# A change to a kernel

A Trainium2 kernel in Tile for eight cores. Each change is traced through the code before it is run; then its result is given, and at the end why.

## The inputs

From the reference program:

~~~python
D_MODEL = 1024
BATCH = 1
SEQ = 1024
DEPTH = 1
N_ATTN_HEADS = 8
ATTN_HEAD_DIM = 64
N_KV_GROUPS = 2
Q_LORA_RANK = 256
N_IDX_HEADS = 8
IDX_HEAD_DIM = 64
TOPK_MAX = 256
Q_BLOCK = 128
N_BUCKETS = 32
MAX_DISTANCE = 128
N_REC_HEADS = 4
REC_HEAD_DIM = 128
CHUNK = 64
FFN_HIDDEN = -(-8 * D_MODEL // (3 * 256)) * 256
ATTN_WIDTH = N_ATTN_HEADS * ATTN_HEAD_DIM
KV_WIDTH = N_KV_GROUPS * ATTN_HEAD_DIM
IDX_Q_WIDTH = N_IDX_HEADS * IDX_HEAD_DIM
REC_WIDTH = N_REC_HEADS * REC_HEAD_DIM
IN_SPLITS = [Q_LORA_RANK, KV_WIDTH, KV_WIDTH, IDX_HEAD_DIM, N_IDX_HEADS,
             REC_WIDTH, REC_WIDTH, REC_WIDTH, REC_WIDTH, 2 * D_MODEL]
IN_WIDTH = sum(IN_SPLITS)
IN_POINTS = [int(p) for p in np.cumsum(IN_SPLITS)[:-1]]
EPS = 1e-6
kernel_name = "hybrid_dsa_hgrn2_gated_block"
_drawn_inputs = setup_float32
def setup_float32(seed: int = 0) -> dict:
    key = jax.random.key(0)
    ks = jax.random.split(key, 20)
    f32 = jnp.float32
    def w(k, shape, fan_in):
        return jax.random.normal(k, shape, f32) * (fan_in ** -0.5)
    def gain(k, shape):
        return 1.0 + 0.02 * jax.random.normal(k, shape, f32)
    return {
        "x": jax.random.normal(ks[0], (BATCH, SEQ, D_MODEL), f32),
        "c": jax.random.normal(ks[1], (BATCH, D_MODEL), f32),
        "w_ada": w(ks[2], (DEPTH, D_MODEL, 6 * D_MODEL), D_MODEL),
        "b_ada": 0.02 * jax.random.normal(ks[3], (DEPTH, 6 * D_MODEL), f32),
        "norm1_w": gain(ks[4], (DEPTH, D_MODEL)),
        "w_in": w(ks[5], (DEPTH, D_MODEL, IN_WIDTH), D_MODEL),
        "q_norm_w": gain(ks[6], (DEPTH, Q_LORA_RANK)),
        "w_uq": w(ks[7], (DEPTH, Q_LORA_RANK, ATTN_WIDTH), Q_LORA_RANK),
        "w_uq_idx": w(ks[8], (DEPTH, Q_LORA_RANK, IDX_Q_WIDTH), Q_LORA_RANK),
        "rel_bias": 0.5 * jax.random.normal(ks[9], (N_BUCKETS, N_ATTN_HEADS), f32),
        "lb_logits": 0.5 * jax.random.normal(ks[10], (DEPTH + 1, REC_WIDTH), f32),
        "rec_norm_w": gain(ks[11], (DEPTH, REC_HEAD_DIM)),
        "w_branch_attn": w(ks[12], (DEPTH, ATTN_WIDTH, D_MODEL), ATTN_WIDTH),
        "w_branch_rec": w(ks[13], (DEPTH, REC_WIDTH, D_MODEL), REC_WIDTH),
        "w_out": w(ks[14], (DEPTH, D_MODEL, D_MODEL), D_MODEL),
        "norm2_w": gain(ks[15], (DEPTH, D_MODEL)),
        "w_ffn_gate": w(ks[16], (DEPTH, D_MODEL, FFN_HIDDEN), D_MODEL),
        "w_ffn_up": w(ks[17], (DEPTH, D_MODEL, FFN_HIDDEN), D_MODEL),
        "w_ffn_down": w(ks[18], (DEPTH, FFN_HIDDEN, D_MODEL), FFN_HIDDEN),
        "final_norm_w": gain(ks[19], (D_MODEL,)),
    }
def setup_float32(seed=0):
    import zlib
    import numpy as np
    out = dict(_drawn_inputs(seed))
    spreads = {}
    factors = {'norm1_w': 5.87,
     'q_norm_w': 8.0,
     'lb_logits': 5.801,
     'rec_norm_w': 8.0,
     'norm2_w': 15.811,
     'final_norm_w': 7.777,
     'rel_bias': 6.254}
    for name, (base, spread) in spreads.items():
        noise = np.random.default_rng([zlib.crc32(name.encode()), seed]).standard_normal(out[name].shape)
        drawn = base * np.exp(spread * noise) if base else spread * noise
        out[name] = __import__('jax').numpy.asarray(drawn.astype(out[name].dtype))
    for name, factor in factors.items():
        out[name] = (out[name] * factor).astype(out[name].dtype)
    return out
def setup_inputs():
    return {k: jnp.asarray(v).astype(jnp.bfloat16) for k, v in setup_float32(0).items()}
~~~

## The kernel

This version passes the check below. Parts that the changes do not touch are left out, as marked.

~~~python
import math
import numpy as np
import concourse.bass as bass
from concourse import mybir
from concourse.replica_groups import get_cc_xor_peer_info
BF = mybir.dt.bfloat16
F16 = mybir.dt.float16
F32 = mybir.dt.float32
U8 = mybir.dt.uint8
ALU = mybir.AluOpType
AF = mybir.ActivationFunctionType
AX = mybir.AxisListType
P = 128
NC = 8
D = 1024
EPS = 1e-6
NEG = -1e30
HID = 2816
NBIS = 9
BIG = 2.0 ** 100
GROUPS = [list(range(8))]
LN_SET = "natural_log_exp_and_others"
SILU_SET = "silu_and_others"
LEVELS = [64, 32, 16, 8, 4, 2, 1]
def input_shard_spec():
    return {"x": (None, ("core_a", "core_b", "hbm"), None)}
def t5_bucket_np(n):
    n = np.asarray(n, np.int64)
    nf = np.maximum(n, 1).astype(np.float32)
    large = 16 + (np.log(nf / np.float32(16)) / np.float32(math.log(8.0)) * np.float32(16)).astype(np.int32)
    large = np.minimum(large, 31)
    return np.where(n < 16, n, large)
def host_tables():
# ... lines 34 to 63 left out
    for c in range(NC):
# ... lines 65 to 73 left out
        pc[c, :, 80:88] = np.arange(1, 9)[None, :]
        pc[c, :, 88:96] = np.where(np.arange(8) < 7 - c, -1e28, 0.0)[None, :]
    t["pc"] = pc
    return t
def kernel(tc, ins, outs):
    nc = tc.nc
    V, S, G, T, SP = nc.vector, nc.scalar, nc.gpsimd, nc.tensor, nc.sync
# ... lines 81 to 87 left out
    with ExitStack() as es:
        cp = es.enter_context(tc.sbuf_pool(name="cp", bufs=1))
        wp = es.enter_context(tc.sbuf_pool(name="wp", bufs=8))
        wk = es.enter_context(tc.sbuf_pool(name="wk", bufs=2))
        pb = es.enter_context(tc.psum_pool(name="pb", bufs=4))
        pa = es.enter_context(tc.psum_pool(name="pa", bufs=2))
        ps = es.enter_context(tc.psum_pool(name="ps", bufs=1))
        dr = es.enter_context(tc.tile_pool(name="dr", bufs=1, space=bass.MemoryType.DRAM))
        bulk = []
        gate = None
        PACE = 3
        def ld(dst, src):
            i = SP.dma_start(dst, src)
            if len(bulk) >= PACE:
                tc.add_manual_dep(i.ins, bulk[-PACE].ins.name, mybir.DependencyInfo(mybir.DependencyClass.Sync, mybir.DependencyReason.DATA), reason="pace")
            if gate is not None:
                tc.add_manual_dep(i.ins, gate.ins.name, mybir.DependencyInfo(mybir.DependencyClass.Sync, mybir.DependencyReason.DATA), reason="gate")
            bulk.append(i)
        def after(i, j):
            tc.add_manual_dep(i.ins, j.ins.name, mybir.DependencyInfo(mybir.DependencyClass.NoSync, mybir.DependencyReason.DATA), reason="order")
        class Gated:
            def __init__(self, eng, ref):
                self.eng, self.ref = eng, ref
            def __getattr__(self, name):
                f = getattr(self.eng, name)
                def call(*a, **k):
                    i = f(*a, **k)
                    after(i, self.ref)
                    return i
                return call
        rows = cp.tile([P, P], BF, name="rows")
        V.memset(rows[:], 0.0)
        crow = cp.tile([8, P], BF, name="crow")
        xs = cp.tile([P, D], BF, name="xs")
        S.dma_start(xs[:], ins["x"][0, :, :])
        eye = cp.tile([P, 2, P], F16, name="eye")
# ... lines 124 to 131 left out
        def wchunk(name):
            return wp.tile([P, 4096], BF, name=name, tag="w")
        pid_sp = SP.partition_id()
        pid_v = V.partition_id()
        pidt = cp.tile([P, 8], BF, name="pidt")
# ... lines 137 to 141 left out
        identb = cp.tile([P, P], BF, name="identb")
        V.tensor_copy(identb[:], ident)
        negb = cp.tile([P, P], BF, name="negb")
        V.tensor_scalar(negb[:], ident, NEG, None, op0=ALU.mult)
        win = ins["w_in"][0, :, :].rearrange("(k p) n -> p k n", p=P)
        wqkv = wchunk("wqkv")[:].rearrange("p (k n) -> p k n", k=8)
        wkx = cp.tile([P, 8, 72], BF, name="wkx")
        ld(wqkv[:, :, 256:512], win[:, :, 256:512])
        ld(wkx[:], win[:, :, 512:584])
        wuq = cp.tile([P, 2, 512], BF, name="wuq", tag="WU")
        wui = cp.tile([P, 2, 512], BF, name="wui", tag="WI")
# ... lines 153 to 155 left out
        lbl = cp.tile([1, 2, 512], BF, name="lbl", tag="X2")
        SP.dma_start(lbl[:], ins["lb_logits"][:, :].unsqueeze(0))
        pmone = cp.tile([1, 2, P], BF, name="pmone")
        V.memset(pmone[:, 0], 1.0)
        V.memset(pmone[:, 1], -1.0)
        pc = cp.tile([P, 96], F32, name="pc")
        ld(pc[:], d_pc[bass.ds(pid_sp, 1), :, :].rearrange("a p n -> (a p) n"))
        relb = cp.tile([32, 8], BF, name="relb")
        G.dma_start(relb, ins["rel_bias"][:, :])
        oh = cp.tile([32, 384], F16, name="oh")
        G.dma_start(oh[:], d_oh[:, :])
        def halves(v, src, kk):
            h = kk // 2
            ld(v[:, 0:h], src[:, 0:h])
            ld(v[:, h:kk], src[:, h:kk])
        def wcols(name, src, c0, n):
            v = wchunk(name)[:, 0:8 * n].rearrange("p (k n) -> p k n", k=8)
            halves(v, src[:, :, c0:c0 + n], 8)
            return v
        def wrows(name, src, r0, kk):
            v = wchunk(name)[:, 0:kk * 1024].rearrange("p (k n) -> p k n", k=kk)
            halves(v, src[r0:r0 + P * kk, :].rearrange("(k p) n -> p k n", p=P), kk)
            return v
        cols = cp.tile([P, 80], F32, name="cols")
        colc = ps.tile([P, 8], BF, name="colc", tag="fil")
        T.transpose(colc[:], crow[:], identb[0:8, 0:8])
        ccol = cp.tile([P, 8], F32, name="ccol")
        V.tensor_copy(ccol[:], colc[:])
        cs = cp.tile([P, 8], F32, name="cs")
        V.tensor_scalar(cs[:], ccol[:], -44.0, None, op0=ALU.max)
        S.activation(cs[:], cs[:], AF.Exp, scale=-1.0)
        S.activation(cs[:], cs[:], AF.Ln, bias=1.0)
        S.activation(cs[:], cs[:], AF.Exp, scale=-1.0)
        V.tensor_mul(cs[:], cs[:], ccol[:])
        cact = cp.tile([P, 8, 2], F16, name="cact")
        V.tensor_copy(cact[:, :, 0], cs[:])
        V.tensor_tensor(cact[:, :, 1], cs[:], cact[:, :, 0], op=ALU.subtract)
        def gather(every, mine, stream):
            with tc.collective(replica_groups=GROUPS, shared_outs=[every[:]], sems=1, stream=stream) as cc:
                (recv,) = cc.sems
                cc.remote_dma_broadcast_einops(every[:], mine[:], remote_sem=recv, repeat="R p f -> S p R f")
                cc.wait_inc(recv, 16, acquire=[every[:]])
        rot = cp.tile([P, 16, 3, P], F16, name="rot", tag="R")
        wkd = cp.tile([P, 8, 2, 64], BF, name="wkd")
        msk = cp.tile([P, D], F32, name="msk", tag="A")
        G.iota(msk[:], [[1, D]], base=0, channel_multiplier=0, allow_small_or_imprecise_dtypes=True)
        pmA = ps.tile([P, 2, 2], F32, name="pmA", tag="sm")
# ... lines 203 to 205 left out
        mmA = cp.tile([P, 2], F32, name="mmA")
        mmA_i = V.tensor_reduce(mmA[:], pmA[:], axis=AX.X, op=ALU.add)
        modA = cp.tile([P, 8, 2], F32, name="modA")
# ... lines 209 to 213 left out
        def gather_mod(both, ref):
            mine = cp.tile([P, 4], F32, name="mineB")
            mine_i = G.tensor_tensor(mine[:], both[:, :, 0], both[:, :, 1], op=ALU.add)
            after(mine_i, ref)
            every = cp.tile([P, 8, 4], F32, name="modB")
            gather(every, mine[:], "B")
            return every, mine_i
        colp = ps.tile([P, P], BF, name="colp", tag="sm")
        T.transpose(colp[:], rows[:], identb[:])
        cols_i = V.tensor_copy(cols[:], colp[:, 0:80])
        def warm(n, pool, tag, ref):
            w = pool.tile([P, 512], F32, name="warm", tag=tag)
            for _ in range(n):
                after(T.matmul(w[:], lhsT=identb[:], rhs=xs[:, 0:512], start=True, stop=True), ref)
        warm(3, pb, "big", pmA_i)
        epst = cp.tile([P, 2], F32, name="epst")
        V.memset(epst[:, 0:1], EPS)
        V.memset(epst[:, 1:2], 0.5 * math.log(D))
        def rstd_of(ssum, n, name, width=1):
            r = cp.tile([P, width], F32, name=name)
            S.activation(r[:], ssum, AF.Ln, scale=1.0 / n, bias=epst[:, 0:1])
            S.activation(r[:], r[:], AF.Exp, scale=-0.5)
            return r
        def rstd_sum(part, last, name):
            r = cp.tile([P, 1], F32, name=name)
            S.activation(r[:], last, AF.Ln, bias=part)
            S.activation(r[:], r[:], AF.Exp, scale=-0.5, bias=epst[:, 1:2])
            return r
        junk = cp.tile([P, D], BF, name="junk")
        ss1 = cp.tile([P, 1], F32, name="ss1")
        S.activation(junk[:], xs[:], AF.Square, accum_out=ss1[:])
        r1 = rstd_of(ss1[:], D, "r1")
        dg1 = cp.tile([P, P], F16, name="dg1", tag="DG")
        after(cols_i, V.tensor_scalar(dg1[:], ident, r1[:], None, op0=ALU.mult))
        tlast = [None]
        def transT(name, src, dg):
            out = [None] * 8
            for g, (k0, k1) in enumerate(((5, 8), (0, 4), (4, 5))):
                t = (ps if g == 2 else pa).tile([P, k1 - k0, P], F32, name=f"{name}{g}", tag="fil" if g == 2 else "acc")
                for k in range(k0, k1):
                    tlast[0] = T.matmul(t[:, k - k0, :], lhsT=src[:, k * P:(k + 1) * P], rhs=dg, start=True, stop=True)
                    out[k] = t[:, k - k0, :]
            return out
        xnT = transT("xnT", xs, dg1[:])
        mA = cp.tile([P, 16], F32, name="mA")
# ... lines 259 to 261 left out
        a1 = cp.tile([P, 8], F32, name="a1")
        V.scalar_tensor_tensor(a1[:], mA[:, 8:16], 1.0, cols[:, 8:16], op0=ALU.add, op1=ALU.mult)
        KO = (5, 0, 6, 1, 7, 2, 3, 4)
        def modT(name, src, a, b):
            t0 = cp.tile([P, 5, P], F16, name=name + "a", tag="Ha")
            t1 = cp.tile([P, 3, P], F16, name=name + "b", tag="Hb")
            out = []
            for k in range(8):
                t = (t0 if k < 5 else t1)[:, k % 5, :]
                out.append(t)
            for k in KO:
                if k < 5:
                    vi = V.tensor_scalar(out[k], src[k], a[:, k:k + 1], b[:, k:k + 1], op0=ALU.mult, op1=ALU.add)
                else:
                    i = S.activation(out[k], src[k], AF.Identity, bias=b[:, k:k + 1], scale=a[:, k:k + 1])
            return out, i, vi
        hT, _, hT_i = modT("hT", xnT, a1, mA)
        def projT(out, w, c0, n, src=hT, nk=8):
            for k in KO:
                T.matmul(out, lhsT=w[:, k, c0:c0 + n], rhs=src[k], start=(k == KO[0]), stop=(k == KO[-1]))
        wuih = cp.tile([P, 2, 512], F16, name="wuih")
        wuqh = cp.tile([P, 2, 512], F16, name="wuqh")
        for w, wh in ((wui, wuih), (wuq, wuqh)):
            for k in range(2):
                i = V.tensor_scalar(wh[:, k, :], w[:, k, :], cols[:, 72 + k:73 + k], None, op0=ALU.mult)
                after(i, hT_i)
        kv_mine = cp.tile([P, 3, P], F16, name="kv_mine")
        kv_all = cp.tile([P, 8, 384], F16, name="kv_all", tag="U")
        warm(2, pb, "big", tlast[0])
        pk = pa.tile([P, 3, P], F32, name="pk", tag="acc")
# ... lines 292 to 298 left out
        ET = mybir.EngineType
        man = tc.manual_schedule(engines={ET.PE, ET.Activation, ET.DVE})
        man.__enter__()
        pq = pa.tile([P, 264], F32, name="pq", tag="acc")
# ... lines 303 to 307 left out
        lbp = ps.tile([P, 512], F32, name="lbp", tag="sm")
        for a in range(2):
            T.matmul(lbp[:], lhsT=pmone[:, a], rhs=lbl[:, a], start=(a == 0), stop=(a == 1))
        pbv = ps.tile([8, 384], F32, name="pbv", tag="fil")
        T.matmul(pbv[:], lhsT=relb, rhs=oh[:], start=True, stop=True)
        cqn = cp.tile([P, 256], F16, name="cqn")
        cqn_i = V.tensor_copy(cqn[:], pq[:, 0:256])
        ssq = cp.tile([P, 1], F32, name="ssq")
        S.activation(junk[:, 0:256], pq[:, 0:256], AF.Square, accum_out=ssq[:])
        bv = cp.tile([8, 384], F16, name="bv")
        S.copy(bv[:], pbv[:])
        wi = cp.tile([P, 8], F32, name="wi")
        V.tensor_copy(wi[:], pq[:, 256:264])
        wab = cp.tile([P, 8], F32, name="wab")
        wmx = cp.tile([P, 1], F32, name="wmx")
        sgn = cp.tile([P, 8], F32, name="sgn")
        V.tensor_scalar(sgn[:], wi[:], 0.0, 2.0, op0=ALU.is_ge, op1=ALU.mult)
        V.tensor_scalar(sgn[:], sgn[:], -1.0, None, op0=ALU.add)
        cqT_p = pa.tile([P, 2, P], F16, name="cqT_p", tag="acc")
        for k in range(2):
            T.transpose(cqT_p[:, k, :], cqn[:, k * P:(k + 1) * P], ident)
        cqT = cp.tile([P, 2, P], F16, name="cqT")
        cqT_i = V.tensor_copy(cqT[:], cqT_p[:])
        rq_ = rstd_of(ssq[:], 256, "rq_")
        c44 = cp.tile([P, 1], F32, name="c44")
        G.memset(c44[:], 44.0)
        lbb = cp.tile([P, 2, 512], F32, name="lbb", tag="LB")
        lb, lb1 = lbb[:, 0, :], lbb[:, 1, :]
        def nat(w, name, tag, pool=ps):
            p = pool.tile([P, 512], F32, name=name, tag=tag)
            for k in range(8):
                T.matmul(p[:], lhsT=hT[k], rhs=w[:, k, :], start=(k == 0), stop=(k == 7))
            return p
        def sigm1(out, src):
            S.activation(out, src, AF.Relu, bias=c44[:])
        def sigm2(out):
            S.activation(out, out, AF.Exp, scale=-1.0, bias=c44[:])
            S.activation(out, out, AF.Ln, bias=1.0)
            S.activation(out, out, AF.Exp, scale=-1.0)
        def sigm_ops(out, src):
            return [lambda: sigm1(out, src),
                    lambda: S.activation(out, out, AF.Exp, scale=-1.0, bias=c44[:]),
                    lambda: S.activation(out, out, AF.Ln, bias=1.0),
                    lambda: S.activation(out, out, AF.Exp, scale=-1.0)]
        lbs = sigm_ops(lb, lbp[:])
        lbs[0]()
        lbs[1]()
        V.tensor_mul(wab[:], wi[:], sgn[:])
        dsg = cp.tile([P, 8, P], F16, name="dsg")
        def dsg_op(h):
            return (G if h % 2 else V).tensor_scalar(dsg[:, h, :], ident, sgn[:, h:h + 1], None, op0=ALU.mult)
        dsg_op(0)
        V.tensor_reduce(wmx[:], wab[:], axis=AX.X, op=ALU.max)
        dsg_op(2)
        V.tensor_scalar(wmx[:], wmx[:], 8.0, 1e-30, op0=ALU.mult, op1=ALU.max)
        dsg_op(4)
        V.reciprocal(wmx[:], wmx[:])
        dsg_op(6)
        rq8 = cp.tile([P, 1], F32, name="rq8")
        V.tensor_scalar(rq8[:], rq_[:], 0.125, None, op0=ALU.mult)
        V.tensor_scalar(wab[:], wab[:], wmx[:], rq_[:], op0=ALU.mult, op1=ALU.mult)
        for h in (1, 3, 5, 7):
            dsg_i = dsg_op(h)
        warm(1, pb, "big", hT_i)
        pqi = pa.tile([P, 8, 64], F32, name="pqi", tag="acc")
        for k in range(2):
            T.matmul(pqi[:].rearrange("p a b -> p (a b)"), lhsT=cqT[:, k, :], rhs=wuih[:, k, :], start=(k == 0), stop=(k == 1))
        pqn = pb.tile([P, 512], F32, name="pqn", tag="big")
        for k in range(2):
            T.matmul(pqn[:], lhsT=cqT[:, k, :], rhs=wuqh[:, k, :], start=(k == 0), stop=(k == 1))
        prf = ps.tile([P, 512], F32, name="prf", tag="fil")
        for k in range(3):
            T.matmul(prf[:], lhsT=hT[k], rhs=wrf[:, k, :], start=(k == 0), stop=False)
        qis = cp.tile([P, 8, 64], F16, name="qis")
        V.tensor_tensor(qis[:], pqi[:], wab[:].unsqueeze(2).to_broadcast([P, 8, 64]), op=ALU.mult)
        qn = cp.tile([P, 4, 2, 64], F16, name="qn", tag="WH")
        S.activation(qn[:].rearrange("p b g d -> p g b d"), pqn[:].rearrange("p (g b d) -> p g b d", g=2, b=4), AF.Copy, scale=rq8[:])
        lbs[2]()
        lbs[3]()
        qiT_p = pa.tile([P, 4, P], F16, name="qiT_p", tag="acc")
# ... lines 388 to 390 left out
        qT_p = ps.tile([P, 4, P], F16, name="qT_p", tag="sm")
        for b in range(4):
            T.transpose(qT_p[:, b, :], qn[:, b].rearrange("p g d -> p (g d)"), ident)
        qT = cp.tile([P, 2, 4, P], F16, name="qT")
        after(G.memset(qT[64:128, 0], 0.0), dsg_i)
        after(G.memset(qT[0:64, 1], 0.0), dsg_i)
        qiT = cp.tile([P, 4, P], F16, name="qiT")
# ... lines 398 to 400 left out
        bvd = dr.tile([8, 384], F16, name="bvd")
        after(G.dma_start(bvd[:], bv[:]), dsg_i)
        nb = cp.tile([P, 8, 256], F16, name="nb")
        src = bvd[:]
        G.dma_start(nb[:], bass.AP(tensor=src.tensor, offset=src.offset, ap=[[1, P], [384, 8], [1, 256]]))
        kva = kv_all[:].rearrange("p r (a b) -> p r a b", a=3)
        rot_i = V.tensor_copy(rot[:, bass.ds(7 - pid_v, 8), 2, :], kva[:, :, 2, :])
        V.tensor_copy(rot[:, bass.ds(7 - pid_v, 8), 0:2, :], kva[:, :, 0:2, :])
        gate = cqn_i
        cmat = cp.tile([P, 9, P], F16, name="cmat")
# ... lines 411 to 413 left out
        mlev = cp.tile([P, 8, 32], U8, name="mlev")
# ... lines 415 to 422 left out
        fg = cp.tile([P, 512], F32, name="fg", tag="F2")
        Pm = cp.tile([P, 4, P], F16, name="Pm")
        Pc = cp.tile([P, 4, 32], F16, name="Pc")
        after(G.memset(Pm[:], 0.0), dsg_i)
        after(G.memset(Pc[:], 0.0), dsg_i)
        mk0 = Gated(G, dsg_i)
        mk0.tensor_scalar(msk[:], msk[:], -1e-7, None, op0=ALU.mult)
        mk3 = msk[:].rearrange("p (s k) -> p s k", s=8)
        mk0.tensor_tensor(mk3, mk3, pc[:, 88:96].unsqueeze(2).to_broadcast([P, 8, P]), op=ALU.add)
        mk0.affine_select(msk[:, 896:1024], msk[:, 896:1024], [[-1, P]], ALU.is_ge, -1e28, base=0, channel_multiplier=1)
        cnt = cp.tile([P, NBIS], F32, name="cnt")
        thr = cp.tile([P, 1], F32, name="thr")
        cmx = cp.tile([P, 1], F32, name="cmx")
        tj = cp.tile([P, 2], F32, name="tj")
        G.memset(cmx[:], 0.0)
        stp = cp.tile([P, NBIS + 1], F32, name="stp")
        G.tensor_copy(thr[:], pc[:, 0:1])
        for it in range(NBIS + 1):
            G.tensor_scalar(stp[:, it:it + 1], pc[:, 1:2], 0.5 ** (it + 1), None, op0=ALU.mult)
        sco = [pa.tile([P, 512], F32, name=f"sco{n}", tag="acc") for n in range(2)]
        def idx_mm(i):
            b, n = i // 2, i % 2
            lg = [pb.tile([P, 512], F32, name=f"lg{i}{u}", tag="big") for u in range(2)]
            for u in range(2):
                T.matmul(lg[u][:], lhsT=qiT[64 * u:64 * u + 64, b, :], rhs=rot[64 * u:64 * u + 64, 4 * n:4 * n + 4, 2, :], start=True, stop=True)
            return lg
        def qT_copy(u):
            S.copy(qT[64 * u:64 * u + 64, u], qT_p[64 * u:64 * u + 64])
# ... lines 451 to 453 left out
        for i in range(8):
            b, n = i // 2, i % 2
            r0 = wk.tile([P, 512], F16, name="r0", tag="r0")
            r1_ = wk.tile([P, 512], F16, name="r1_", tag="r1")
            S.activation(r0[:], lgs[i][0][:], AF.Relu)
            V.tensor_scalar(r1_[:], lgs[i][1][:], 0.0, None, op0=ALU.max)
            if i in fgs:
                fgs[i]()
            if i + 2 < 8:
                lgs.append(idx_mm(i + 2))
            for u, r in enumerate((r0, r1_)):
                sco_i = T.matmul(sco[n][:], lhsT=dsg[:, 2 * b + u, :], rhs=r[:], start=(i < 2 and u == 0), stop=(i >= 6 and u == 1))
        st = cp.tile([P, 16], F32, name="st")
        c18 = cp.tile([P, 1], F32, name="c18")
        G.memset(c18[:], 1e-18)
        junk2 = cp.tile([P, D], BF, name="junk2")
        s32 = cp.tile([P, D], F32, name="s32", tag="B")
        h0, h1 = slice(0, 512), slice(512, 1024)
        S.activation(junk[:, h0], sco[0][:], AF.Identity, accum_out=st[:, 13:14])
        V.tensor_scalar(junk[:, h1], sco[1][:], 1.0, 0.0, op0=ALU.mult, op1=ALU.add, accum_out=st[:, 14:15])
        S.activation(junk2[:, h0], sco[0][:], AF.Square, scale=1.0 / 32.0, accum_out=st[:, 0:1])
        S.activation(junk2[:, h1], sco[1][:], AF.Square, scale=1.0 / 32.0, accum_out=st[:, 1:2])
        V.tensor_tensor(s32[:, h0], sco[0][:], msk[:, h0], op=ALU.add)
        mean = st[:, 2:3]
# ... lines 478 to 483 left out
        S.activation(st[:, 4:5], st[:, 3:4], AF.Ln, bias=c18[:])
        S.activation(st[:, 6:7], st[:, 4:5], AF.Exp, scale=-0.5)
        st_i = S.activation(st[:, 5:6], st[:, 4:5], AF.Exp, scale=0.5)
        s16 = cp.tile([P, D], BF, name="s16")
        V.tensor_scalar(s16[:], s32[:], mean, st[:, 6:7], op0=ALU.subtract, op1=ALU.mult)
        def first(i, e):
            after(i, sco_i if e is T else st_i)
            return i
        G.tensor_scalar(lb1, lb, -1.0, 1.0, op0=ALU.mult, op1=ALU.add)
        G.tensor_mul(fg[:], fg[:], lb1)
        G.tensor_add(fg[:], fg[:], lb)
        kk = cp.tile([P, 512], F16, name="kk")
        G.tensor_scalar(kk[:], fg[:], -1.0, 1.0, op0=ALU.mult, op1=ALU.add)
        g16 = cp.tile([P, 512], F16, name="g16")
        pri = nat(wri, "pri", "fil")
        vv = cp.tile([P, 512], F16, name="vv")
        S.copy(vv[:], pri[:])
        prq = ps.tile([P, 4, P], F32, name="prq", tag="sm")
# ... lines 502 to 504 left out
        sq = cp.tile([P, 512], F32, name="sq", tag="F1")
        rqc = cp.tile([P, 512], F32, name="rqc", tag="F3")
# ... lines 507 to 512 left out
        kT_p = ps.tile([P, 4, P], F16, name="kT_p", tag="fil")
        for h in range(4):
            T.transpose(kT_p[:, h, :], kk[:, h * P:(h + 1) * P], ident)
        kkT = cp.tile([P, 4, P], F16, name="kkT")
        S.copy(kkT[:], kT_p[:])
        eT = cp.tile([P, 4, 8, P], F16, name="eT", tag="E")
        qk = cp.tile([P, 7, 4, P], F16, name="qk", tag="Q")
        cm8 = cmat[:, 0:8, :].rearrange("p a b -> p (a b)")
        pes = {}
        def decay_mm(h):
            for n in range(2):
                pe_ = (pb if h == 3 else pa).tile([P, 512], F32, name=f"pe{h}{n}", tag="big" if h == 3 else "acc")
                T.matmul(pe_[:], lhsT=g16[:, h * P:(h + 1) * P], rhs=cm8[:, 512 * n:512 * n + 512], start=True, stop=True)
                pes[h, n] = pe_
        def decay_exp(h):
            for n in range(2):
                S.activation(eT[:, h, 4 * n:4 * n + 4].rearrange("p a b -> p (a b)"), pes[h, n][:], AF.Exp)
        pgs = {}
        def gate_mm(i, half, pool=pb, tag="big"):
            if half == 0:
                pgs[i] = pool.tile([P, 512], F32, name=f"pg{i}", tag=tag)
            for b in (2 * half, 2 * half + 1):
                projT(pgs[i][:, b * P:(b + 1) * P], wgt[i], b * P, P)
        sg = cp.tile([P, 512], F16, name="sg", tag="F3b")
        gat = cp.tile([P, 16, P], F16, name="gat")
        gatf = gat[:].rearrange("p a b -> p (a b)")
        def gate_copy(i):
            S.copy(gatf[:, 512 * i:512 * i + 512], pgs[i][:])
        u_mine = cp.tile([P, 520], F16, name="u_mine")
        u_all = cp.tile([P, 8, 520], F16, name="u_all", tag="U")
        qqT = cp.tile([P, 4, P], F16, name="qqT")
        decay_mm(0)
        pend = ps.tile([P, 512], F32, name="pend", tag="fil")
        T.matmul(pend[:], lhsT=cmat[:, 8, :], rhs=g16[:], start=True, stop=True)
        decay_exp(0)
        kend = cp.tile([P, 512], F16, name="kend", tag="KR")
# ... lines 549 to 551 left out
        ptot = ps.tile([P, 4], F32, name="ptot", tag="fil")
# ... lines 553 to 556 left out
        ld4 = cp.tile([P, 4], F32, name="ld4")
# ... lines 558 to 562 left out
        pu = ps.tile([P, 4, P], F32, name="pu", tag="fil")
# ... lines 564 to 580 left out
        gate_copy(2)
        jk_i = G.tensor_scalar(junk2[:], s16[:], -1e3, -BIG, op0=ALU.max, op1=ALU.mult)
        for l, n in enumerate(LEVELS):
            ev = eT[:, :, l, :].rearrange("p h (b two n) -> p h b two n", two=2, n=n)
            ov = qk[:, l].rearrange("p h (b two n) -> p h b two n", two=2, n=n)
# ... lines 586 to 589 left out
        qA = cp.tile([P, 4, P], F16, name="qA")
        def top(it, part):
            if part == 0:
                V.scalar_tensor_tensor(tj[:, 1:2], cnt[:, it:it + 1], 256.0, cnt[:, it:it + 1], op0=ALU.is_lt, op1=ALU.mult)
            else:
                V.tensor_tensor(cmx[:], cmx[:], tj[:, 1:2], op=ALU.max)
        for it in range(NBIS):
            V.tensor_scalar(junk[:], s16[:], thr[:], 0.0, op0=ALU.is_ge, op1=ALU.add, accum_out=cnt[:, it:it + 1])
# ... lines 598 to 609 left out
        yv = cp.tile([P, D], F32, name="yv", tag="C")
# ... lines 611 to 614 left out
        m8 = cp.tile([P, 8], F32, name="m8")
        V.max(m8[:], yv[:])
        V.tensor_scalar(st[:, 11:12], rr, 8.5, lo, op0=ALU.is_ge, op1=ALU.mult)
        j8 = cp.tile([P, 8], F32, name="j8")
        V.scalar_tensor_tensor(j8[:], pc[:, 80:88], rr, m8[:], op0=ALU.is_equal, op1=ALU.mult, accum_out=st[:, 10:11])
        V.tensor_scalar(st[:, 12:13], st[:, 10:11], st[:, 11:12], -1e27, op0=ALU.add, op1=ALU.max)
        sel = cp.tile([P, D], BF, name="sel")
        V.tensor_scalar(sel[:], s32[:], st[:, 12:13], NEG, op0=ALU.is_lt, op1=ALU.mult)
        oat = pa.tile([P, 8, 64], F32, name="oat", tag="acc")
        lsum = cp.tile([P, 8], F32, name="lsum")
        nmax = cp.tile([P, 8], F32, name="nmax")
        nm0 = cp.tile([P, 8], F32, name="nm0")
        scs, mss, prs, pTs, pTps = [], [], [], [], []
        def hd(i):
            return i // 2 + 4 * (i % 2)
        def att_mm(i):
            b, u = i // 2, i % 2
            sc = [pb.tile([P, 512], F32, name=f"sc{i}{n}", tag="big") for n in range(2)]
            for n in range(2):
                T.matmul(sc[n][:], lhsT=qT[:, u, b, :], rhs=rot[:, 4 * n:4 * n + 4, 0, :], start=True, stop=(n == 0))
            T.matmul(sc[1][:, 256:512], lhsT=anti, rhs=nb[:, hd(i), :], start=False, stop=True)
            scs.append(sc)
        def att_ms(i, between=None):
            h = hd(i)
            ms = cp.tile([P, D], F32, name="ms", tag="C" if i % 2 == 0 else "B")
            for n in range(2):
                hs = slice(512 * n, 512 * n + 512)
                V.tensor_tensor_reduce(ms[:, hs], scs[i][n][:], sel[:, hs], scale=-1.0, scalar=nm0[:, h:h + 1] if n else 3e38, op0=ALU.add, op1=ALU.min, accum_out=(nmax if n else nm0)[:, h:h + 1])
                if n == 0 and between is not None:
                    between()
            mss.append(ms)
        def att_exp(i):
            h = hd(i)
            pr = wk.tile([P, D], F16, name="pr", tag="pr")
            S.activation(pr[:], mss[i][:], AF.Exp, bias=nmax[:, h:h + 1], scale=-1.0, accum_out=lsum[:, h:h + 1])
            prs.append(pr)
        def att_tr(i):
            pT_p = (ps if i % 2 else pa).tile([P, 8, P], F16, name="pT_p", tag="sm" if i % 2 else "acc")
            for j in range(8):
                T.transpose(pT_p[:, j, :], prs[i][:, j * P:(j + 1) * P], ident)
            pTps.append(pT_p)
            pTs.append(wk.tile([P, 8, P], F16, name="pT", tag="pT"))
        def att_pv(i):
            for j in range(8):
                T.matmul(oat[:, hd(i), :], lhsT=pTs[i][:, j, :], rhs=rot[:, j, 1, 64 * (i % 2):64 * (i % 2) + 64], start=(j == 0), stop=(j == 7))
        ONV = (1, 5, 6)
        wj = cp.tile([P, 4, 7], F32, name="wj")
        def state_weights():
            ldm = cp.tile([P, 8, 4], F32, name="ldm")
            G.tensor_tensor(ldm[:], u_all[:, :, 512:516], u_all[:, :, 516:520], op=ALU.add)
            G.tensor_tensor(ldm[:], ldm[:], pc[:, 8:16].unsqueeze(2).to_broadcast([P, 8, 4]), op=ALU.mult)
            for j in range(6, 0, -1):
                G.tensor_tensor(ldm[:, j], ldm[:, j], ldm[:, j + 1], op=ALU.add)
            wj_i = G.tensor_tensor(wj[:, :, 0:7], ldm[:, 1:8].rearrange("p j h -> p h j"), pc[:, 72:79].unsqueeze(1).to_broadcast([P, 4, 7]), op=ALU.add)
            return wj_i
        def state_scale(ref):
            S.activation(wj[:].rearrange("p a b -> p (a b)"), wj[:].rearrange("p a b -> p (a b)"), AF.Exp)
            for j in range(7):
                uj = u_all[:, j, 0:512].rearrange("p (h d) -> p h d", h=4)
                us_i = G.tensor_tensor(uj, uj, wj[:, :, j:j + 1].to_broadcast([P, 4, P]), op=ALU.mult)
                if j == 1:
                    after(us_i, ref)
            return us_i
        lev = []
        def wide_mm(h0):
            if not lev:
                lev.append(ps.tile([P, 4, P], F32, name="pA", tag="fil"))
            for h in (h0, h0 + 1):
                for l, s0, n in ((0, 0, 64), (1, 0, 32), (1, 64, 32)):
                    T.matmul(lev[0][s0:s0 + n, h, s0 + n:s0 + 2 * n], lhsT=qk[:, l, h, s0:s0 + n], rhs=qk[:, l, h, s0 + n:s0 + 2 * n], start=True, stop=True)
        def wide_copy(k):
            s0, n = ((0, 64), (0, 32), (64, 32))[k]
            V.tensor_copy(Pm[s0:s0 + n, :, s0 + n:s0 + 2 * n], lev[0][s0:s0 + n, :, s0 + n:s0 + 2 * n])
        def near_mm(l0, l1):
            pC = ps.tile([P, 4, 4, 32], F32, name="pC", tag="fil")
            for l in range(l0, l1):
                for h in range(4):
                    for j in range(4):
                        js = slice(32 * j, 32 * j + 32)
                        a, b = (qk[:, l, h, js], qk[:, l, h, js]) if l < 7 else (kkT[:, h, js], qqT[:, h, js])
                        T.matmul(pC[js, l - l0, h, :], lhsT=a, rhs=b, start=True, stop=True, tile_position=(0, 32 * j))
            lev.append(pC)
        def near_copy(l0, l1):
            for l in range(l0, l1):
                V.copy_predicated(Pc[:], mlev[:, l, :].unsqueeze(1).to_broadcast([P, 4, 32]), lev[-1][:, l - l0])
        def near_place():
            for j in range(4):
                js = slice(32 * j, 32 * j + 32)
                V.tensor_copy(Pm[js, :, js], Pc[js])
        pm_t = []
        mmB = cp.tile([P, 4, 2], F32, name="mmB")
        mB = cp.tile([P, 32], F32, name="mB")
        a2 = cp.tile([P, 8], F32, name="a2")
        mg = cp.tile([P, 2, 8], F16, name="mg")
        po_t = []
        def pmB_mm():
            pm = ps.tile([P, 4, 2], F32, name="pmB", tag="fil")
            pm_t.append(pm)
            for b in range(4):
                for k in range(8):
                    T.matmul(pm[:, b, :], lhsT=wadaBv[:, k, b * P:(b + 1) * P], rhs=cact[:, k, :], start=(k == 0), stop=(k == 7))
        def modB_chain():
            after(G.tensor_tensor(mB[:], modB[:].rearrange("p a b -> p (a b)"), cols[:, 40:72], op=ALU.add), us_i)
            G.tensor_scalar(mg[:, 0, :], mB[:, 0:8], 0.5, None, op0=ALU.mult)
            G.tensor_copy(mg[:, 1, :], mB[:, 24:32])
            G.tensor_scalar(a2[:], mB[:, 16:24], 1.0, None, op0=ALU.add)
            G.tensor_tensor(a2[:], a2[:], cols[:, 16:24], op=ALU.mult)
        gbp = []
        def gb_mm(q):
            g = pb.tile([P, 512], F32, name=f"gbp{q}", tag="big")
            for k in range(4):
                r = 4 * q + k
                T.matmul(g[:, k * P:(k + 1) * P], lhsT=ident[0:16, r:r + 1].to_broadcast([16, P]), rhs=mgT[:], start=True, stop=True)
            gbp.append(g)
        sso = cp.tile([P, 4], F32, name="sso")
        def sso_op(h):
            S.activation(junk[:, 0:128], po_t[0][:, h, :], AF.Square, accum_out=sso[:, h:h + 1])
        def po_mm(h):
            if not po_t:
                po_t.append(ps.tile([P, 4, P], F32, name="po", tag="fil"))
            po = po_t[0]
            for j in range(7):
                T.matmul(po[:, h, :], lhsT=qA[:, h, :], rhs=u_all[:, j, h * P:(h + 1) * P], start=(j == 0), stop=False)
            T.matmul(po[:, h, :], lhsT=Pm[:, h, :], rhs=vv[:, h * P:(h + 1) * P], start=False, stop=True)
# ... lines 739 to 742 left out
        for i in range(10):
            cv = i - 2 if i - 2 in ONV else None
            def vcopy(c=cv, i=i):
                if c is not None:
                    V.tensor_copy(pTs[c][:], pTps[c][:])
                if i == 2:
                    for k in range(3):
                        wide_copy(k)
                if i == 4:
                    near_copy(2, 6)
                if i == 5:
                    near_copy(6, 8)
                if i == 6:
                    near_place()
            if i + 1 < 8:
                att_mm(i + 1)
            if i < 8:
                att_ms(i, vcopy)
            else:
                vcopy()
            if 1 <= i < 9:
                att_exp(i - 1)
            if 2 <= i < 9 and cv is None:
                S.copy(pTs[i - 2][:], pTps[i - 2][:])
            if 3 <= i < 9:
# ... lines 768 to 796 left out
        mgT_p = pb.tile([16, P], F16, name="mgT_p", tag="big")
        T.transpose(mgT_p[:], mg[:].rearrange("p a b -> p (a b)"), ident)
        mgT = cp.tile([16, P], F16, name="mgT")
        V.tensor_copy(mgT[:], mgT_p[:])
        gbt = cp.tile([P, 2, D], F16, name="gbt")
        gb = [gbt[:, 0, :], gbt[:, 1, :]]
        def gb_copy(q):
            S.copy(gb[q // 2][:, 512 * (q % 2):512 * (q % 2) + 512], gbp[q][:])
        linv = cp.tile([P, 8], F32, name="linv")
        V.reciprocal(linv[:], lsum[:])
        att_pv(7)
        def fill(n, tag="sm"):
            w = ps.tile([P, 512], F32, name="warm", tag=tag)
            for _ in range(n):
                w_i = T.matmul(w[:], lhsT=identb[:], rhs=xs[:, 0:512], start=True, stop=True)
            return w_i
# ... lines 813 to 815 left out
        on = cp.tile([P, 8, 64], F16, name="on", tag="ON")
        V.tensor_tensor(on[:], oat[:], linv[:].unsqueeze(2).to_broadcast([P, 8, 64]), op=ALU.mult)
        ro = rstd_of(sso[:], 128, "ro", 4)
        S.preload_act_table_set(SILU_SET)
        S.activation(sg[:], sg[:], AF.Silu)
        S.activation(gatf[:, 0:1024], gatf[:, 0:1024], AF.Tanh, scale=0.5)
        gb_copy(0)
        gb_copy(1)
        S.activation(gatf[:, 1024:2048], gatf[:, 1024:2048], AF.Tanh, scale=0.5)
        S.preload_act_table_set(LN_SET)
        oT_p = pa.tile([P, 4, P], F16, name="oT_p", tag="acc")
# ... lines 827 to 830 left out
        recn = cp.tile([P, 4, P], F16, name="recn", tag="F2")
        V.tensor_tensor(recn[:], po_t[0][:], ro[:].unsqueeze(2).to_broadcast([P, 4, P]), op=ALU.mult)
        oT = cp.tile([P, 4, P], F16, name="oT")
        V.tensor_copy(oT[:], oT_p[:])
        rec = cp.tile([P, 512], F16, name="rec", tag="KR")
# ... lines 836 to 839 left out
        SPARE = {4: "Q", 5: "U", 6: "R"}
        for i in range(11):
            c = cp.tile([P, 4096], BF, name=f"wgu{i}", tag=SPARE[i]) if i in SPARE else wchunk(f"wgu{i}")
# ... lines 843 to 846 left out
        fnw = cp.tile([P, D], BF, name="fnw", tag="X")
        fnr = cp.tile([1, 2, 512], BF, name="fnr", tag="WI")
        SP.dma_start(fnr[:].rearrange("p a b -> p (a b)"), ins["final_norm_w"][:].unsqueeze(0))
        wd_s = ins["w_ffn_down"][0, :, :].rearrange("(k p) n -> p k n", p=P)
        wdA, wdR = {}, {}
        def wd_main(q):
            wdA[q] = wchunk(f"wdA{q}")[:].rearrange("p (k n) -> p k n", k=16)
            halves(wdA[q][:, 0:8], wd_s[:, 0:8, 256 * q:256 * q + 256], 8)
            halves(wdA[q][:, 8:16], wd_s[:, 8:16, 256 * q:256 * q + 256], 8)
        def wd_rest(m):
            v = wchunk(f"wdR{m}")[:, 0:3072].rearrange("p (a k n) -> p a k n", a=2, k=6)
            for a in range(2):
                q = 2 * m + a
                ld(v[:, a], wd_s[:, 16:22, 256 * q:256 * q + 256])
                wdR[q] = v[:, a]
# ... lines 862 to 867 left out
        def branch_mm(w, src, n, name):
            py = pb.tile([P, 512], F32, name=f"py{name}{n}", tag="big")
            for b in range(4):
                for k in range(4):
                    T.matmul(py[:, b * P:(b + 1) * P], lhsT=w[:, k, (4 * n + b) * P:(4 * n + b + 1) * P], rhs=src[:, k, :], start=(k == 0), stop=(k == 3))
            return py
        def branch_gate(py, first, n, name):
            o = cp.tile([P, 512], F16, name=f"{name}{n}", tag=f"{name}{n}")
            c0 = 128 * first + 512 * n
            V.scalar_tensor_tensor(o[:], gatf[:, c0:c0 + 512], 1.0, py[:], op0=ALU.add, op1=ALU.mult)
            return o
        pa0 = branch_mm(wba_v, oT, 0, "ma")
        rT_p = ps.tile([P, 4, P], F16, name="rT_p", tag="fil")
        for k in range(4):
            T.transpose(rT_p[:, k, :], rec[:, k * P:(k + 1) * P], ident)
        recT = cp.tile([P, 4, P], F16, name="recT", tag="ON")
        V.tensor_scalar(recT[:], rT_p[:], cols[:, 74:75], None, op0=ALU.mult)
        pa1 = branch_mm(wba_v, oT, 1, "ma")
        matt = [branch_gate(pa0, 0, 0, "ma"), branch_gate(pa1, 0, 1, "ma")]
# ... lines 887 to 891 left out
        mixT = []
        for n, py in enumerate((pr0, pr1)):
            mrec.append(branch_gate(py, 8, n, "mr"))
            V.tensor_tensor(matt[n][:], matt[n][:], mrec[n][:], op=ALU.add)
            mixT += [matt[n][:, k * P:(k + 1) * P] for k in range(4)]
        pw = [pa.tile([P, 512], F32, name=f"pw{n}", tag="acc") for n in range(2)]
        pw2 = ps.tile([P, 256], F32, name="pw2", tag="sm")
        WS = [(pw[0][:], 0, 512), (pw[1][:, 0:256], 512, 768), (pw2[:], 768, 1024)]
# ... lines 900 to 907 left out
        ss2 = cp.tile([P, 3], F32, name="ss2")
        x2h = cp.tile([P, D], F16, name="x2h", tag="X2")
        for n, (out, c0, c1) in enumerate(WS):
            hs = slice(c0, c1)
            V.tensor_tensor(x2h[:, hs], out, gb[0][:, hs], op=ALU.mult)
            V.tensor_tensor(x2h[:, hs], x2h[:, hs], xs[:, hs], op=ALU.add)
            S.activation(junk[:, hs], x2h[:, hs], AF.Square, accum_out=ss2[:, n:n + 1])
        V.tensor_scalar(ss2[:, 0:1], ss2[:, 0:1], ss2[:, 1:2], D * EPS, op0=ALU.add, op1=ALU.add)
        r2 = rstd_sum(ss2[:, 0:1], ss2[:, 2:3], "r2")
        dg2 = cp.tile([P, P], F16, name="dg2", tag="DG")
        V.tensor_scalar(dg2[:], ident, r2[:], None, op0=ALU.mult)
        x2T = transT("x2T", x2h, dg2[:])
        h2T, last, _ = modT("h2T", x2T, a2, mB[:, 8:16])
        after(S.preload_act_table_set(SILU_SET), last)
        man.__exit__(None, None, None)
        hid = cp.tile([P, 22, P], BF, name="hid", tag="E")
        for i in range(11):
            if i == 6:
                for a, tag in enumerate(("fil", "sm")):
                    fnp = ps.tile([P, 512], F32, name="fnp", tag=tag)
                    after(T.matmul(fnp[:], lhsT=pmone[:, 0], rhs=fnr[:, a], start=True, stop=True), last)
                    after(S.copy(fnw[:, 512 * a:512 * a + 512], fnp[:]), last)
            ph = [pb.tile([P, 512], F32, name=f"ph{a}", tag="big") for a in range(2)]
            for a in range(2):
                for b in range(2):
                    projT(ph[a][:, b * P:(b + 1) * P], wgu[i][:, a], b * P, P, src=h2T)
            sgt = wk.tile([P, 2, P], F32, name="sgt", tag="r0")
            last = S.activation(sgt[:], ph[0][:, 0:256].rearrange("p (a b) -> p a b", a=2), AF.Silu)
            V.tensor_tensor(hid[:, 2 * i:2 * i + 2, :], sgt[:], ph[1][:, 0:256].rearrange("p (a b) -> p a b", a=2), op=ALU.mult)
        man2 = tc.manual_schedule(engines={ET.PE, ET.Activation, ET.DVE})
        man2.__enter__()
        after(S.preload_act_table_set(LN_SET), last)
        x3 = cp.tile([P, D], F32, name="x3", tag="B")
        xf = cp.tile([P, D], F32, name="xf", tag="C")
        ss3 = cp.tile([P, 4], F32, name="ss3")
        y0 = cp.tile([P, 512], BF, name="y0", tag="WU")
        y1 = cp.tile([P, 512], BF, name="y1", tag="KR")
        ys = (y0, y1)
        for q in range(4):
            hs = slice(256 * q, 256 * q + 256)
            pf = (pa if q < 2 else pb).tile([P, 256], F32, name=f"pf{q}", tag="acc" if q < 2 else "big")
            KD = list(range(22)) if q < 3 else list(range(16, 22)) + list(range(16))
            for k in KD:
                T.matmul(pf[:], lhsT=hid[:, k, :], rhs=wdR[q][:, k - 16, :] if k >= 16 else wdA[q][:, k, :], start=(k == KD[0]), stop=(k == KD[-1]))
            V.tensor_tensor(x3[:, hs], pf[:], gb[1][:, hs], op=ALU.mult)
            V.tensor_tensor(x3[:, hs], x3[:, hs], x2h[:, hs], op=ALU.add)
            S.activation(junk[:, hs], x3[:, hs], AF.Square, accum_out=ss3[:, q:q + 1])
            if q == 3:
                V.tensor_tensor(xf[:, hs], x3[:, hs], fnw[:, hs], op=ALU.mult)
            else:
                G.tensor_tensor(xf[:, hs], x3[:, hs], fnw[:, hs], op=ALU.mult)
            if q == 2:
                V.tensor_scalar(ss3[:, 0:1], ss3[:, 0:1], ss3[:, 1:2], D * EPS, op0=ALU.add, op1=ALU.add)
                V.tensor_tensor(ss3[:, 0:1], ss3[:, 0:1], ss3[:, 2:3], op=ALU.add)
        r3 = rstd_sum(ss3[:, 0:1], ss3[:, 3:4], "r3")
        V.tensor_scalar(y0[:, 0:384], xf[:, 0:384], r3[:], None, op0=ALU.mult)
        S.activation(y0[:, 384:512], xf[:, 384:512], AF.Copy, scale=r3[:])
        S.activation(y1[:, 0:256], xf[:, 512:768], AF.Copy, scale=r3[:])
        V.tensor_scalar(y1[:, 256:512], xf[:, 768:1024], r3[:], None, op0=ALU.mult)
        man2.__exit__(None, None, None)
        ya = [wp.tile([P, 8, 512], BF, name=f"y_all{n}", tag="w") for n in range(2)]
        o = outs[0][0, :, :].rearrange("(r p) d -> p r d", r=8)
        HS = [slice(512 * n, 512 * n + 512) for n in range(2)]
        for n in range(2):
            SP.dma_start(o[:, 0, HS[n]], ys[n][:])
        with tc.collective(replica_groups=GROUPS, shared_outs=[ya[0][:], ya[1][:]], sems=4, stream="y") as cc:
            for arm in tc.SwitchCoreId([mybir.EngineType.Pool], n=128):
                rank = arm.logical % 8
                def route(r):
                    return get_cc_xor_peer_info(arm.logical - rank + r, r, node_id_4=arm.node_id_4)
                lanes = [bin(route(r).peer_dma_mask).count("1") for r in range(1, 8)]
                near = [r for r in range(1, 8) if lanes[r - 1] == max(lanes)]
                if rank == 0:
                    cc.wait_entry_barrier(synchronizes=[ya[0][:], ya[1][:]])
                    for far in range(2):
                        ranks = [r for r in range(1, 8) if (r not in near) == bool(far)]
                        if not ranks:
                            continue
                        for n in range(2):
                            cc.wait_inc(cc.sems[2 * far + n], sum(lanes[r - 1] for r in ranks), acquire=[ya[n][:, r, :] for r in ranks])
                            for r0 in ranks:
                                if r0 - 1 in ranks:
                                    continue
                                r1 = r0
                                while r1 + 1 in ranks:
                                    r1 += 1
                                G.dma_start(o[:, r0:r1 + 1, HS[n]], ya[n][:, r0:r1 + 1, :])
                else:
                    to, far = route(rank), int(rank not in near)
                    for n in range(2):
                        cc.remote_dma(ya[n][:, rank, :], ys[n][:], remote_sem=cc.sems[2 * far + n], pid=to.peer_pid, routing_id=to.peer_routing_id, dma_engine_mask=to.peer_dma_mask)
~~~

## The check

Each version is built for the chip and then run in the instruction-level simulator with its race detector on. The run must end, and the outputs must be finite and agree with the reference within bounds. A version can fail by a data race, a semaphore race, a deadlock, NaN or inf, wrong values, a read of memory that it has not written, or a refusal by the build. The simulator fills memory that was never written with NaN and refuses most reads of bytes that still belong to an earlier tile. Tile gives a tile its slot at its first write; tiles of one tag take their slots in the order in which the code first writes them, while other ready work may be reordered; a deadlock over slots is found when the kernel is built.

## Change 1, to the kernel above

~~~diff
--- before.py
+++ after.py
@@ -727,6 +727,8 @@
                 T.matmul(g[:, k * P:(k + 1) * P], lhsT=ident[0:16, r:r + 1].to_broadcast([16, P]), rhs=mgT[:], start=True, stop=True)
             gbp.append(g)
         sso = cp.tile([P, 4], F32, name="sso")
+        r3a = cp.tile([P, 8], F32, name="r3a")
+        G.memset(r3a[:], 1.0)
         def sso_op(h):
             S.activation(junk[:, 0:128], po_t[0][:, h, :], AF.Square, accum_out=sso[:, h:h + 1])
         def po_mm(h):
@@ -937,8 +939,14 @@
         man2 = tc.manual_schedule(engines={ET.PE, ET.Activation, ET.DVE})
         man2.__enter__()
         after(S.preload_act_table_set(LN_SET), last)
+        ya = [wp.tile([P, 8, 512], BF, name=f"y_all{n}", tag="w") for n in range(2)]
+        for n in range(2):
+            G.memset(ya[n][:], 0.0)
         x3 = cp.tile([P, D], F32, name="x3", tag="B")
-        xf = cp.tile([P, D], F32, name="xf", tag="C")
+        zA = cp.tile([P, 512], BF, name="zA", tag="F2")
+        zB = cp.tile([P, 256], BF, name="zB", tag="F3b")
+        zC = cp.tile([P, 256], BF, name="zC", tag="ON")
+        zs = (zA[:, 0:256], zA[:, 256:512], zB[:], zC[:])
         ss3 = cp.tile([P, 4], F32, name="ss3")
         y0 = cp.tile([P, 512], BF, name="y0", tag="WU")
         y1 = cp.tile([P, 512], BF, name="y1", tag="KR")
@@ -952,47 +960,39 @@
             V.tensor_tensor(x3[:, hs], pf[:], gb[1][:, hs], op=ALU.mult)
             V.tensor_tensor(x3[:, hs], x3[:, hs], x2h[:, hs], op=ALU.add)
             S.activation(junk[:, hs], x3[:, hs], AF.Square, accum_out=ss3[:, q:q + 1])
-            if q == 3:
-                V.tensor_tensor(xf[:, hs], x3[:, hs], fnw[:, hs], op=ALU.mult)
-            else:
-                G.tensor_tensor(xf[:, hs], x3[:, hs], fnw[:, hs], op=ALU.mult)
+            V.tensor_tensor(zs[q], x3[:, hs], fnw[:, hs], op=ALU.mult)
             if q == 2:
                 V.tensor_scalar(ss3[:, 0:1], ss3[:, 0:1], ss3[:, 1:2], D * EPS, op0=ALU.add, op1=ALU.add)
                 V.tensor_tensor(ss3[:, 0:1], ss3[:, 0:1], ss3[:, 2:3], op=ALU.add)
         r3 = rstd_sum(ss3[:, 0:1], ss3[:, 3:4], "r3")
-        V.tensor_scalar(y0[:, 0:384], xf[:, 0:384], r3[:], None, op0=ALU.mult)
-        S.activation(y0[:, 384:512], xf[:, 384:512], AF.Copy, scale=r3[:])
-        S.activation(y1[:, 0:256], xf[:, 512:768], AF.Copy, scale=r3[:])
-        V.tensor_scalar(y1[:, 256:512], xf[:, 768:1024], r3[:], None, op0=ALU.mult)
+        V.tensor_scalar(y0[:], zA[:], r3[:], None, op0=ALU.mult)
+        V.tensor_scalar(y1[:, 0:256], zB[:], r3[:], None, op0=ALU.mult)
+        V.tensor_scalar(y1[:, 256:512], zC[:], r3[:], None, op0=ALU.mult)
         man2.__exit__(None, None, None)
-        ya = [wp.tile([P, 8, 512], BF, name=f"y_all{n}", tag="w") for n in range(2)]
         o = outs[0][0, :, :].rearrange("(r p) d -> p r d", r=8)
         HS = [slice(512 * n, 512 * n + 512) for n in range(2)]
         for n in range(2):
             SP.dma_start(o[:, 0, HS[n]], ys[n][:])
-        with tc.collective(replica_groups=GROUPS, shared_outs=[ya[0][:], ya[1][:]], sems=4, stream="y") as cc:
+        PARTS = [(zA[:], ya[0][:]), (zB[:], ya[1][:, :, 0:256]), (zC[:], ya[1][:, :, 256:512]), (r3[:], r3a[:].unsqueeze(2))]
+        with tc.collective(replica_groups=GROUPS, shared_outs=[ya[0][:], ya[1][:], r3a[:]], sems=4, stream="y") as cc:
             for arm in tc.SwitchCoreId([mybir.EngineType.Pool], n=128):
                 rank = arm.logical % 8
                 def route(r):
                     return get_cc_xor_peer_info(arm.logical - rank + r, r, node_id_4=arm.node_id_4)
-                lanes = [bin(route(r).peer_dma_mask).count("1") for r in range(1, 8)]
-                near = [r for r in range(1, 8) if lanes[r - 1] == max(lanes)]
                 if rank == 0:
-                    cc.wait_entry_barrier(synchronizes=[ya[0][:], ya[1][:]])
-                    for far in range(2):
-                        ranks = [r for r in range(1, 8) if (r not in near) == bool(far)]
-                        if not ranks:
-                            continue
-                        for n in range(2):
-                            cc.wait_inc(cc.sems[2 * far + n], sum(lanes[r - 1] for r in ranks), acquire=[ya[n][:, r, :] for r in ranks])
-                            for r0 in ranks:
-                                if r0 - 1 in ranks:
-                                    continue
-                                r1 = r0
-                                while r1 + 1 in ranks:
-                                    r1 += 1
-                                G.dma_start(o[:, r0:r1 + 1, HS[n]], ya[n][:, r0:r1 + 1, :])
+                    cc.wait_entry_barrier(synchronizes=[ya[0][:], ya[1][:], r3a[:]])
+                    lanes = sum(bin(route(r).peer_dma_mask).count("1") for r in range(1, 8))
+                    for n, (src, dst) in enumerate(PARTS):
+                        cc.wait_inc(cc.sems[n], lanes, acquire=[dst])
                 else:
-                    to, far = route(rank), int(rank not in near)
-                    for n in range(2):
-                        cc.remote_dma(ya[n][:, rank, :], ys[n][:], remote_sem=cc.sems[2 * far + n], pid=to.peer_pid, routing_id=to.peer_routing_id, dma_engine_mask=to.peer_dma_mask)
+                    to = route(rank)
+                    for n, (src, dst) in enumerate(PARTS):
+                        cc.remote_dma(dst[:, rank, :], src, remote_sem=cc.sems[n], pid=to.peer_pid, routing_id=to.peer_routing_id, dma_engine_mask=to.peer_dma_mask)
+        for r in range(1, 8):
+            for n in range(2):
+                v = ya[n][:, r, :]
+                if r in (3, 6):
+                    S.activation(v, v, AF.Copy, scale=r3a[:, r:r + 1])
+                else:
+                    V.tensor_scalar(v, v, r3a[:, r:r + 1], None, op0=ALU.mult)
+                SP.dma_start(o[:, r, HS[n]], v)
~~~

### Trace

**1. The diff, hunk by hunk.**
- Hunk 1: a new tile `r3a` [P,8] F32 in `cp` (its own tag), set to 1.0 by Pool.
- Hunk 2: `ya` (two [P,8,512] BF tiles, tag "w") is created before the down projection and set to 0.0 by Pool. `xf` (tag "C") goes. `zA` (tag "F2"), `zB` ("F3b") and `zC` ("ON") come.
- Hunk 3, loop: `x3 * fnw` is now always on DVE, into `zs[q]` in BF.
- Hunk 3, scaling: `y0` and `y1` come from `zA`, `zB`, `zC`, all on DVE.
- Hunk 3, collective: four parts, one semaphore each, with `r3a` added to `shared_outs`. The near/far split goes, and so do the output DMAs inside the rank 0 arm.
- Hunk 3, tail: on every core, 14 in-place scalings of `ya[n][:, r, :]`, each followed by an SP DMA.

**2. Slots of tag "w".** The pool has `bufs=8`. The `wgu` loop takes 8 chunks from it (11 minus the three in `SPARE`), then four `wdA` and two `wdR`. Some of those calls are left out.
Can the early `memset` of `ya` wait on a slot that only a later instruction frees? The six `wd` chunks are read in the projection loop, which leaves 8 - 6 = 2 slots, exactly the two `ya` need. Those two are freed by the FFN matmuls reading the last `wgu` chunks, which stand before `man2`. No matmul of the final loop waits on Pool, because the Pool multiplication into `xf` has gone. No cycle forms. A `ya` tile has 8*512*2 = 8192 bytes, the same as a 4096-element BF chunk.

**3. The reused single-buffer tags.**
- "F2" last held `recn`, F16 512 columns, 1024 bytes. `zA` has 512*2 = 1024.
- "F3b" held `sg`, 1024 bytes. `zB` has 512.
- "ON" held `on`, then `recT`, 1024 bytes. `zC` has 512.

Could a `zs` write precede the last read of an older holder? `recT` feeds the recurrent branch matmuls and `recn`/`sg` feed `rec`. All of that precedes `mixT`, `x2h` and the FFN in code, and Tile makes a new holder wait for the old one's accessors. Nothing printed after `zA` takes these tags. `r3a` grows the space by 32 bytes a partition.

**4. The projection loop by hand.**
- q=0: `hs` = 0:256, `zs[0]` = `zA[:, 0:256]`.
- q=1: 256:512 goes to `zA[:, 256:512]`.
- q=2: 512:768 goes to `zB`, then `ss3` columns 0, 1 and 2 are summed into column 0.
- q=3: 768:1024 goes to `zC`.

`r3` is then formed from `ss3[:, 0:1]` and `ss3[:, 3:4]` as before. `y0` takes 512 columns of `zA`; `y1` takes 256 of `zB` and 256 of `zC`. Every byte of the four pieces is written before it is read. The DVE operands are SBUF tiles of equal width with an fp32 [P,1] scalar, which is legal.

**5. Rounding.** `x3 * fnw` is now rounded to BF before scaling by `r3`, and the product is rounded again. That adds one relative error of about 2^-9 to an output that is BF anyway. There is no `accum_out` on the BF writes and no BF running sum. This is small against any bound fit for a BF kernel.

**6. Who sends to whom.** For an arm with `rank` r≠0, `route(rank)` is the xor-r peer of its own number, core 0 of the group. Core 0 therefore receives from ranks 1 to 7 and nobody else receives, as before. Rank r writes `dst[:, r, :]`:
- part 0: `ya[0][:, r, :]`, [P,512], from `zA`;
- part 1: `ya[1][:, r, 0:256]`, from `zB`;
- part 2: `ya[1][:, r, 256:512]`, from `zC`;
- part 3: `r3a[:].unsqueeze(2)` is [P,8,1], so `dst[:, r, :]` is [P,1], matching `r3[:]`.

Dtypes match in each pair, so no DMA casts. Regions of different senders and parts are disjoint.

**7. Semaphore values.** Can the wait on `cc.sems[n]` pass with a part missing? Each sender adds the bit count of its mask to `cc.sems[n]`, as the earlier code also counted. `lanes` is now the sum over r = 1..7, which is everything that semaphore receives, at most 7*16 = 112. The Trainium skill's DMA page says a partial count shows nothing about which bytes landed; here only the complete total satisfies the wait. Parts 0 to 3 use semaphores 0 to 3, and `sems=4`. Dropping the near/far split merges two totals into one and leaves no shared threshold.

**8. The removed block.** Its waits were per rank group, each followed by a Pool DMA of those ranks. Their place is taken by waits acquiring whole parts and a tail outside the switch. `acquire=[dst]` includes index 0, which no peer writes. Index 0 was set by the `memset` and the tail starts at r=1, so that breadth exposes nothing.

**9. Memset against remote writes.** On core 0, `G.memset(ya[n][:], 0.0)` and a peer's DMA touch the same bytes. Is the order fixed? `ya[0]`, `ya[1]` and `r3a` are all in `shared_outs` and in `synchronizes` of the entry barrier, the handshake that already kept peers out of slots the `wgu` matmuls were reading. Declared as outputs, they carry a write-after-write dependency on the `memset`, so core 0's readiness follows it. No printed line shows an earlier shared output with a prior local write, so this is the least supported point.

**10. The tail on core 0.** For r=1, n=0, DVE reads `ya[0][:, 1, :]` and `r3a[:, 1:2]`. Both were acquired on Pool inside the arm, the switch is one scheduled unit, and Tile orders later readers of its tiles behind it. At r=3 and r=6 ScalarE does the scaling with `AF.Copy` and an fp32 [P,1] scale, the form already used for `qn`. At r=7 DVE again. Each SP DMA reads `v` after its scaling, and `o[:, r, HS[n]]` never overlaps `o[:, 0, ...]`.

**11. The tail on the other seven cores.** Would it read memory never written? Nobody sends there, but `ya` is 0.0 and `r3a` is 1.0 from the memsets, so 0*1 = 0 is written out. The earlier version left those output rows unwritten on these cores and passed, so the complete result is the one on core 0.

**12. Tiny transfers.** `r3` goes as 4 bytes per partition into neighbouring words of `r3a` from seven peers. The skill notes that writes below 512 B take a read-modify-write path, listed as a line-rate matter. Byte ranges stay disjoint, so no conflict follows from the code.

**13. Weighing.** No certain fault was met. The riskiest new access is the peers' DMA into `ya` and `r3a` on core 0 after the local memsets. What closes it is `shared_outs=[ya[0][:], ya[1][:], r3a[:]]`: core 0's readiness follows the memsets. If that fails, a data race is the likeliest failure. The forecast is a pass.

Verdict before the run: it passes the check (chance of passing: 71 in 100).

### Result

The version passed the check.

## Why change 1 passed

A near version read memory that it had not written, or went out of bounds:

~~~text
concourse.bass_interp.WorkerFailure: Worker process crashed during simulation: 2 (exit code 1), 3 (exit code 1), 6 (exit code 1), 8 (exit code 1)
Worker 2 raised RuntimeError: Attempt to read data for sbuf tensor y_all0_2218 (id: 222) accessed memory that's potentially conflicting with
- wgu9_1469 (line 133, id: 181)
(The other workers' errors are in this exception's `raised`, and on stderr.)
~~~

From that version to this one:

~~~diff
--- before.py
+++ after.py
@@ -940,4 +940,7 @@
         man2.__enter__()
         after(S.preload_act_table_set(LN_SET), last)
+        ya = [wp.tile([P, 8, 512], BF, name=f"y_all{n}", tag="w") for n in range(2)]
+        for n in range(2):
+            G.memset(ya[n][:], 0.0)
         x3 = cp.tile([P, D], F32, name="x3", tag="B")
         zA = cp.tile([P, 512], BF, name="zA", tag="F2")
@@ -967,5 +970,4 @@
         V.tensor_scalar(y1[:, 256:512], zC[:], r3[:], None, op0=ALU.mult)
         man2.__exit__(None, None, None)
-        ya = [wp.tile([P, 8, 512], BF, name=f"y_all{n}", tag="w") for n in range(2)]
         o = outs[0][0, :, :].rearrange("(r p) d -> p r d", r=8)
         HS = [slice(512 * n, 512 * n + 512) for n in range(2)]
~~~

The riskiest access is the new tail. `for r in range(1, 8)` stands outside the switch, so all eight cores read `ya[n][:, r, :]`, while `cc.remote_dma(dst[:, rank, :], ...)` targets the xor peer, core 0 of the group, alone. On the other seven cores no peer's data ever lands there.

The deciding rule comes from the check and the message: in the simulator most reads need bytes that the new tile itself has written, and the tail's read of `ya` is one of them. `G.memset(ya[n][:], 0.0)` supplies that on every core, and `G.memset(r3a[:], 1.0)` does so for the scales.

The near version lacked the `ya` memset. Its message says a read of `y_all0` met bytes of `wgu9`. Eight `wgu` chunks, then four `wdA` and two `wdR`, pass through eight slots of tag "w", so the first `ya` falls on the slot of `wgu9`, the seventh of the eight. The reader is likely the tail's `V.tensor_scalar(v, v, ...)` at r=1; the message does not name it. Before the change only the rank 0 arm read `ya`, after its acquired counts.

On core 0 the tail is held by `cc.wait_inc(cc.sems[n], lanes, acquire=[dst])`: later readers wait for the count, and the join pads the arms that announce none. `shared_outs` keeps peers' writes behind the memset: core 0's readiness follows it.

The trace in hindsight. Step 11 decided it: nobody sends to the other seven cores, and the memsets write what their tail reads. The near run confirms that.

Step 10 is false in "acquired on Pool inside the arm": `cc.wait_inc` by default executes nothing on Pool; the later readers of `ya` and `r3a` wait for the count themselves, the largest over the arms after the join.

The pass settles step 9's doubt, the memset against remote writes, for the simulator. Step 12 leaves open on the chip whether 4-byte writes from seven peers into neighbouring words, on a read-modify-write path, can disturb one another: not run.

Step 2 rested partly on left-out lines for the `wd` calls; the message's `wgu9` agrees with its slot count. Its reason "because the Pool multiplication into `xf` has gone" is wrong, though its conclusion holds: no matmul of that loop depended on `xf`, so that multiplication never held one. Step 3 rested on left-out lines for the readers of `recn`, `sg` and `recT`.

To carry over. When a read of a collective's destination moves out of one rank's arm to all cores, check who writes those bytes on the cores that receive nothing, for every tile that the moved code reads.
